# A change to a kernel

A Trainium2 kernel in raw Bass. Each change is traced through the code before it is run; then its result is given, and at the end why.

## The inputs

From the reference program:

~~~python
D_MODEL = 1024
BATCH = 1
SEQ = 1024
DEPTH = 1
D_CONV = 512
CONV_K = 3
N_HEADS = 8
HEAD_DIM = 64
D_ATTN = N_HEADS * HEAD_DIM
N_IDX_HEADS = 8
IDX_DIM = 64
TOPK_MAX = 256
Q_BLOCK = 128
N_BUCKETS = 32
MAX_EXACT = 16
MAX_DISTANCE = 128
D_FF = -(-8 * D_MODEL // (3 * 256)) * 256
EPS = 1e-6
PROJ_SIZES = (
    D_CONV, D_CONV, D_CONV,
    D_ATTN, HEAD_DIM, HEAD_DIM,
    N_IDX_HEADS * IDX_DIM, IDX_DIM,
    N_IDX_HEADS,
    D_MODEL, D_MODEL,
)
N_PROJ = int(sum(PROJ_SIZES))
PROJ_SPLITS = [int(v) for v in np.cumsum(PROJ_SIZES)[:-1]]
DEPTH_2 = 2
N_A = DEPTH_2 // 2
N_B = DEPTH_2 - N_A
EXPAND = 2
A_WIDTH = EXPAND * D_MODEL
POOL_WINDOWS = (2, 4, 8, 16)
N_POOL_GROUPS = len(POOL_WINDOWS)
GROUP_WIDTH = A_WIDTH // N_POOL_GROUPS
N_HEADS_2 = D_MODEL // HEAD_DIM
N_KV_HEADS = max(1, N_HEADS_2 // 8)
GQA_GROUPS = N_HEADS_2 // N_KV_HEADS
B_WIDTH = N_HEADS_2 * HEAD_DIM
WINDOW = 128
BLOCK = 128
NEG_INF = -1e30
_drawn_inputs = setup_inputs
def setup_inputs(seed=0):
    out = dict(first_inputs(seed))
    for name, value in second_inputs(seed + 1).items():
        if name != "x":
            out[name + "_2"] = value
    return out
def setup_inputs(seed=0):
    import zlib
    import numpy as np
    out = dict(_drawn_inputs(seed))
    spreads = {}
    factors = {'b_gate': 8.0,
     'g_ffn': 4.18,
     'g_final': 2.687,
     'norm_g_2': 4.14,
     'ada_b_2': 3.817,
     'a_scale_2': 3.036,
     'kv_norm_g_2': 8.0,
     'kv_ada_b_2': 8.0,
     'b_sinks_2': 37.023,
     'rel_bias_2': 3.197}
    for name, (base, spread) in spreads.items():
        noise = np.random.default_rng([zlib.crc32(name.encode()), seed]).standard_normal(out[name].shape)
        drawn = base * np.exp(spread * noise) if base else spread * noise
        out[name] = __import__('jax').numpy.asarray(drawn.astype(out[name].dtype))
    for name, factor in factors.items():
        out[name] = (out[name] * factor).astype(out[name].dtype)
    return out
~~~

## The kernel

This version passes the check below. Parts that the changes do not touch are left out, as marked.

~~~python
from contextlib import ExitStack
import numpy as np
import concourse.bass as bass
from concourse import mybir
F32 = mybir.dt.float32
FR = mybir.dt.float32r
ALU = mybir.AluOpType
ACT = mybir.ActivationFunctionType
AXX = mybir.AxisListType.X
S = 1024
NT = 8
DFF = 2816
# ... lines 13 to 15 left out
NEG = -1.0e30
# ... lines 17 to 19 left out
V_GMIX, V_GFFN, V_GFIN, V_NORM, V_ADAB, V_KVG, V_KVB, V_SCALE, V_GATE, V_CONV, V_C, V_FIN2 = (
    0, 8, 16, 24, 40, 88, 96, 112, 128, 144, 156, 164)
V_ALL = 172
class Tok:
    __slots__ = ("eng", "idx", "sem", "val", "needed")
    def __init__(self, eng=None, idx=None, sem=None, val=None):
        self.eng, self.idx, self.sem, self.val, self.needed = eng, idx, sem, val, False
class Later:
    def matmul(self, *a, **k):
        return lambda e: e.matmul(*a, **k)
    def transpose(self, *a, **k):
        return lambda e: e.transpose(*a, **k)
    def activation(self, *a, **k):
        return lambda e: e.activation(*a, **k)
    def tensor_tensor(self, *a, **k):
        return lambda e: e.tensor_tensor(*a, **k)
    def scalar_tensor_tensor(self, *a, **k):
        return lambda e: e.scalar_tensor_tensor(*a, **k)
    def tensor_scalar(self, *a, **k):
        return lambda e: e.tensor_scalar(*a, **k)
    def tensor_copy(self, *a, **k):
        return lambda e: e.tensor_copy(*a, **k)
    def reciprocal(self, *a, **k):
        return lambda e: e.reciprocal(*a, **k)
    def memset(self, *a, **k):
        return lambda e: e.memset(*a, **k)
    def affine_select(self, *a, **k):
        return lambda e: e.affine_select(*a, **k)
    def max(self, *a, **k):
        return lambda e: e.max(*a, **k)
    def match_replace(self, *a, **k):
        return lambda e: e.match_replace(*a, **k)
    def tensor_tensor_reduce(self, *a, **k):
        return lambda e: e.tensor_tensor_reduce(*a, **k)
    def tensor_reduce(self, *a, **k):
        return lambda e: e.tensor_reduce(*a, **k)
LATER = Later()
class Queues:
# ... lines 58 to 60 left out
    def op(self, eng, fn, *after):
        fn = fn(LATER)
        t = Tok(eng, len(self.q[eng]))
        self.q[eng].append((fn, flat(after), t, None))
        return t
    def load(self, out, in_, sem, *after, eng="sp"):
        self.dma[sem] = self.dma.get(sem, 0) + 16
        t = Tok(sem=sem, val=self.dma[sem])
        self.q[eng].append((lambda e: e.dma_start(out, in_), flat(after), t, sem))
        return t
    def last(self, *engs):
        return [self.q[e][-1][2] for e in engs if self.q[e]]
    def emit(self, nc, ctx):
# ... lines 74 to 79 left out
        for e, q in self.q.items():
            n = 0
            for _, _, t, sem in q:
                if sem is None and t.needed:
# ... lines 84 to 87 left out
        def run(e, name):
            seen = {}
            for fn, after, t, sem in self.q[name]:
# ... lines 91 to 95 left out
                if sem is not None:
# ... lines 97 to 106 left out
        def _(e):
            run(e, "pe")
        @block.scalar
        def _(e):
            run(e, "act")
        @block.vector
        def _(e):
            run(e, "dve")
        @block.gpsimd
        def _(e):
# ... lines 117 to 127 left out
class Slot:
    def __init__(self, t, name):
        self.t, self.name, self.free = t, name, []
class Ring:
    def __init__(self, slots):
        self.slots, self.n = slots, 0
    def take(self):
        s = self.slots[self.n % len(self.slots)]
        self.n += 1
        return s
class Net:
    def __init__(self, nc, A, out, consts, plan, mem):
        self.nc, self.A, self.out, self.C, self.plan, self.mem = nc, A, out, consts, plan, mem
        self.Q = Queues()
        self.units = []
        self.n_dma = self.n_split = 0
# ... lines 144 to 149 stand in the diff
            self.mem[key] = self.nc.alloc_sbuf_tensor_at(
                name, [parts, cols], dt, offset=BASE + tile * T + off)
        return self.mem[key]
    def main(self, name, i, dt=F32, cols=S, off=0):
        return self.at(name, MAIN + i, cols, dt, off)
    def dram(self, name, shape):
        if name not in self.mem:
            self.mem[name] = self.nc.dram_tensor(name, shape, F32)
        return self.mem[name].ap()
    def setup(self):
        self.raw = [Slot(self.at(f"raw{i}", i), f"raw{i}") for i in range(3)]
        self.wh = [Slot(self.at(f"wh{i}", 3 + i, dt=FR), f"wh{i}") for i in range(3)]
        self.wl = [Slot(self.at(f"wl{i}", 6 + i, dt=FR), f"wl{i}") for i in range(3)]
        self.tmp = Ring([Slot(self.at(f"tmp{i}", 10 + i), f"tmp{i}") for i in range(5)])
        if "ps" not in self.mem:
            self.mem["ps"] = [self.nc.alloc_psum_tensor(f"ps{i}", [128, S], F32) for i in range(4)]
        self.ps = Ring([Slot(t, f"ps{i}") for i, t in enumerate(self.mem["ps"])])
# ... lines 167 to 171 left out
        self.ident = small("ident", 128)
        self.ones = small("ones", 128)
        self.flip = small("flip", 128)
        self.vec = small("vec", V_ALL)
        self.mod = small("mod", 64)
        self.gs = small("gs", 24)
        self.iw = small("iw", 64)
        self.cact = small("cact", 8)
        self.r8 = small("r8", 16)
        self.eps = small("eps", 1)
        self.st = small("st", 128)
        self.m8 = small("m8", 16)
        self.sk = small("sk", 16)
        self.invc = small("invc", 16 * 4)
        assert o[0] <= T, o[0]
        self.oneh = self.at("oneh", 51, 384, parts=32)
# ... lines 188 to 203 stand in the diff
        v, h, lo = raw.t[:, 0:cols], wh.t[:, 0:cols], wl.t[:, 0:cols]
        a = self.Q.op("act", lambda e: e.activation(h, v, ACT.Copy), self.loaded[j], wh.free)
        eng = self.lo_eng
# ... lines 207 to 230 stand in the diff
        return [(lambda t: t[:, 0:nk * n].rearrange("p (k n) -> p k n", k=nk), src)]
    def gemm(self, unit, nk, n, acts, col0=0, m=128):
        wh, wl, toks = unit
        ps = self.ps.take()
        WH = wh.t[:, 0:nk * n].rearrange("p (k n) -> p k n", k=nk)
        WL = wl.t[:, 0:nk * n].rearrange("p (k n) -> p k n", k=nk)
        first = list(toks) + list(ps.free)
        ps.free = []
        for k in range(nk):
            hi, lo, atok = acts[k]
            wk, lk = WH[:, k, col0:col0 + m], WL[:, k, col0:col0 + m]
            seq = [(wk, hi, 0), (wk, hi, 1), (wk, lo, 0), (wk, lo, 1), (lk, hi, 0), (lk, hi, 1)]
            for i, (w, a, h) in enumerate(seq):
                o, r = ps.t[0:m, h * 512:h * 512 + 512], a[:, h * 512:h * 512 + 512]
                t = self.Q.op("pe", lambda e, o=o, w=w, r=r, s=(k == 0 and i < 2), z=(k == nk - 1 and i >= 4):
# ... lines 246 to 252 stand in the diff
                      a, after, free)
        return [a, b]
    def split_ps(self, src, hi, lo, *after, scale=1.0, free=()):
        a = self.Q.op("act", lambda e: e.activation(hi, src, ACT.Copy, scale=scale), after, free)
        b = self.Q.op("dve", lambda e: e.scalar_tensor_tensor(
            out=lo, in0=src, scalar=scale, in1=hi.bitcast(F32), op0=ALU.mult, op1=ALU.subtract), a, free)
        return [a, b]
    def prods(self, o, L, R, first, last, after):
        seq = [(L[0], R[0]), (L[0], R[1]), (L[1], R[0])]
        for i, (a, b) in enumerate(seq):
            t = self.Q.op("pe", lambda e, a=a, b=b, s=(first and i == 0), z=(last and i == 2):
                          e.matmul(o, a, b, start=s, stop=z), after if i == 0 else None)
        return t
    def rstd(self, X, xtok):
        Q = self.Q
# ... lines 268 to 282 left out
        ps = self.ps.take()
# ... lines 284 to 287 left out
        ps.free = []
        a = Q.op("act", lambda e: e.activation(self.r8[:, 0:8], ps.t[:, 0:8], ACT.Sqrt,
                                               bias=self.eps[:, 0:1], scale=1.0 / S), m, Q.last("dve"))
        r = Q.op("dve", lambda e: e.reciprocal(self.r8[:, 8:16], self.r8[:, 0:8]), a)
        ps.free = [a]
# ... lines 293 to 304 left out
        rb.free = []
        acc.free, dg.free = [m], [m2]
        return rb, m2
    def scaled(self, X, xtok, rb, rtok, g, hi, lo, free, shift=None):
        Q, toks = self.Q, []
        for j in range(NT):
            s = self.tmp.take()
            a = Q.op("dve", lambda e, j=j, s=s: e.scalar_tensor_tensor(
                out=s.t[:, :], in0=X[j][:, :], scalar=g(j), in1=rb.t[:, :], op0=ALU.mult, op1=ALU.mult),
                xtok[j], rtok, s.free)
            if shift is not None:
                a2 = Q.op("act", lambda e, j=j, s=s: e.activation(s.t[:, :], s.t[:, :], ACT.Identity,
# ... lines 317 to 323 stand in the diff
        return toks
    def acts(self, hi, lo, toks):
        return [(h, l, t) for h, l, t in zip(hi, lo, toks)]
    def build(self):
        Q, A = self.Q, self.A
        self.loaded, self.ready, self.n_w = {}, {}, 0
        self.setup()
        C = self.C
        c0 = [Q.load(self.ident[:, :], C["ident"], "c"), Q.load(self.flip[:, :], C["flip"], "c"), Q.load(self.oneh[:, :], C["oneh"], "c"),
              Q.load(self.rel[:, 0:8], A["rel_bias"], "c"), Q.load(self.rel[:, 8:24], A["rel_bias_2"], "c"),
# ... lines 334 to 339 left out
        for name, r in rows:
# ... lines 341 to 348 left out
            src = flatv.rearrange("(r p) -> r p", p=128)
# ... lines 350 to 358 left out
        X = [self.main(f"xt{j}", 16 + j) for j in range(NT)]
# ... lines 360 to 362 left out
        ps = self.ps.take()
# ... lines 364 to 366 left out
        vv = Q.op("dve", lambda e: e.tensor_copy(self.vec[:, :], ps.t[:, 0:V_ALL]), tv)
        ps.free = [vv]
        va.free = vb.free = [tv]
        vec = lambda base: (lambda j: self.vec[:, base + j:base + j + 1])
        ca = Q.op("act", lambda e: e.activation(self.cact[:, :], self.vec[:, V_C:V_C + 8], ACT.Silu), vv)
        ps = self.ps.take()
# ... lines 373 to 375 left out
        ps.free = [t]
# ... lines 377 to 380 left out
        hi = [self.main(f"ah{j}", j, FR) for j in range(NT)]
        lo = [self.main(f"al{j}", 8 + j, FR) for j in range(NT)]
# ... lines 383 to 385 left out
        qh = [self.main(f"qh{j}", 16 + j, FR) for j in range(4)]
        ql = [self.main(f"ql{j}", 20 + j, FR) for j in range(4)]
        KE, KO, LE, LO = (self.main(f"kp{i}", 24 + i, FR) for i in range(4))
# ... lines 389 to 392 left out
        ps, t = self.gemm(u, 8, 72, h, m=72)
        t = Q.op("act", lambda e, ps=ps: e.activation(kt[0:72, :], ps.t[0:72, :], ACT.Copy), t, dead)
        ps.free = [t]
        ktt = self.k_pads(kt, kt2, (KE, LE, KO, LO), [t, zz], "swap0", [])
        ps = self.ps.take()
# ... lines 398 to 405 left out
        ps.free = [t]
        iwt = t
        qt = []
# ... lines 409 to 414 left out
        smt = {}
# ... lines 416 to 419 left out
        SM = [SMt[:, off[b]:off[b + 1]] for b in range(NT)]
# ... lines 421 to 457 left out
        for j in range(4):
# ... lines 459 to 481 left out
            t2 = Q.op("act", lambda e, ps=ps, x3=x3: e.activation(x3.t[:, :], ps.t[:, :], ACT.Copy), t, x3.free)
# ... lines 483 to 489 left out
        for j in range(16):
# ... lines 491 to 493 left out
            t = Q.op("act", lambda e, ps=ps, g=g, j=j: e.activation(g.t[:, :], ps.t[:, :], ACT.Sigmoid,
                                                                   bias=vec(V_GATE)(j)), t, g.free, vv)
# ... lines 496 to 499 left out
        ps, t = self.gemm(u, 8, 128, h)
        t = Q.op("act", lambda e, ps=ps: e.activation(kt[:, :], ps.t[:, :], ACT.Copy), t, ktt)
        ps.free = [t]
        kvt = t
        ktt = self.k_pads(kt, kt2, (KE, LE, KO, LO), [t], "swap1", index_done)
        qt = []
        for j in range(4):
            u = self.unit(self.w8(W, C_Q + 128 * j))
            ps, t = self.gemm(u, 8, 128, h)
            s = self.tmp.take()
            t = Q.op("act", lambda e, ps=ps, s=s: e.activation(s.t[:, :], ps.t[:, :], ACT.Copy), t, s.free)
            ps.free = [t]
            t = self.split(s.t[:, :], qh[j][:, :], ql[j][:, :], t, free=index_done)
# ... lines 513 to 530 stand in the diff
        oh = [self.main(f"oh{j}", 8 + j, FR) for j in range(4)]
        ol = [self.main(f"ol{j}", 12 + j, FR) for j in range(4)]
        zz = self.zero_v([(VE, 64), (VLE, 64), (VO, 0), (VLO, 0)], projected)
# ... lines 534 to 601 stand in the diff
        ctk = []
        for j in range(4):
            s = self.tmp.take()
            t = Q.load(s.t[:, :], cv[j * 128:j * 128 + 128, :], "ld_" + s.name, s.free, cvt[j])
            t = self.split(s.t[:, :], ch[j][:, :], cl[j][:, :], t, free=attended)
            s.free = t
            ctk.append(t)
        mtile = [24 + j for j in range(12)] + [0, 1, 2, 3]
        mh = [self.main(f"mh{j}", mtile[j], FR) for j in range(8)]
# ... lines 611 to 613 left out
        for j in range(8):
# ... lines 615 to 621 left out
            t2 = Q.load(s2.t[:, :], gd_[1024 + j * 128:1024 + j * 128 + 128, :], "ld_" + s2.name, s2.free, gt[8 + j])
            t = Q.op("dve", lambda e, s=s, ya=ya: e.tensor_tensor(s.t[:, :], ya.t[:, :], s.t[:, :], ALU.mult), t, ta)
            ya.free = [t]
            t2 = Q.op("dve", lambda e, s2=s2, yb=yb: e.tensor_tensor(s2.t[:, :], yb.t[:, :], s2.t[:, :], ALU.mult), t2, tb)
# ... lines 626 to 634 left out
        X = [self.main(f"X{j}", 8 + j) for j in range(NT)]
# ... lines 636 to 645 left out
        hi = [self.main(f"bh{j}", 16 + j, FR) for j in range(NT)]
        lo = [self.main(f"bl{j}", 24 + j, FR) for j in range(NT)]
        gtile = [32, 33, 34, 35, 0, 1, 2, 3, 4, 5, 6, 7]
        self.G = Ring([Slot((self.main(f"gh{i}", gtile[i], FR), self.main(f"gl{i}", gtile[6 + i], FR)), f"g{i}")
                       for i in range(6)])
        rb, rtok = self.rstd(X, xtok)
        done = Q.last("pe")
        for s in self.G.slots:
# ... lines 654 to 659 stand in the diff
        for gi, gn in enumerate(groups):
            tiles = []
            for i in range(gn):
                f = base + i
                u = self.unit(self.w8(A["w_ffn_gate"][0], 128 * f))
                pg, tg = self.gemm(u, 8, 128, h)
                u = self.unit(self.w8(A["w_ffn_up"][0], 128 * f))
                pu, tu = self.gemm(u, 8, 128, h)
                tiles.append(self.glu(pg, tg, pu, tu))
                if i == 0 and pend is not None:
                    self.down(pend, A["w_ffn_down"][0], X, xtok)
# ... lines 671 to 676 stand in the diff
                out=X[j][:, :], in0=X[j][:, :], scalar=vec(V_GFIN)(j), in1=rb.t[:, :], op0=ALU.mult, op1=ALU.mult),
                xtok[j], rtok)]
        rb.free = xtok[7]
        rb, rtok = self.rstd(X, xtok)
        gs = lambda i: (lambda j: self.gs[:, 8 * i + j:8 * i + j + 1])
        md = lambda c: (lambda j: self.mod[:, c + j:c + j + 1])
        htok = self.scaled(X, xtok, rb, rtok, gs(0), hi, lo, Q.last("pe"), shift=md(0))
        h = self.acts(hi, lo, htok)
        Wi = A["a_w_in_2"][0]
        pend = None
        for g in range(4):
            pt = []
# ... lines 689 to 696 left out
            def gated(i, py, ty, pz, tz):
# ... lines 698 to 700 left out
                sc = vec(V_SCALE)(4 * g + i)
# ... lines 702 to 733 left out
        ps, t = self.gemm(u, 8, 128, h)
        t1 = Q.op("act", lambda e, ps=ps: e.activation(kx0[0:64, :], ps.t[0:64, :], ACT.Copy), t, pooled_done)
        t1 = Q.op("act", lambda e, ps=ps: e.activation(kx1[64:128, :], ps.t[64:128, :], ACT.Copy), t, pooled_done)
        ps.free = [t1]
# ... lines 738 to 740 left out
        ps, t = self.gemm(u, 8, 128, h)
        vtt = Q.op("act", lambda e, ps=ps: e.activation(vt_[:, :], ps.t[:, :], ACT.Copy), t, pooled_done)
        ps.free = [vtt]
# ... lines 744 to 748 left out
        qd = self.dram("qd", [2048, S])
        qdt = []
# ... lines 751 to 761 left out
        qz_done = [Q.last("pe", "dve", "act"), xst, htok]
        KP = [self.main(f"k2p{i}", 16 + i, FR) for i in range(4)]
        VP = [self.main(f"v2p{i}", 20 + i, FR) for i in range(4)]
        T2 = self.main("t2", 24, cols=2048)
        ptb = [(self.main(f"p2h{i}", 26 + i, FR), self.main(f"p2l{i}", 28 + i, FR)) for i in range(2)]
        ptf = [qz_done, qz_done]
        qtile = [30, 31, 35, 0]
        qb = [(self.main(f"q2h{i}", qtile[i], FR), self.main(f"q2l{i}", qtile[2 + i], FR)) for i in range(2)]
        qf = [qz_done, qz_done]
        otile = [5, 1, 2, 3, 6, 7, 8, 9, 10, 11, 12, 13, 14, 15, 32, 4]
        oh = [self.main(f"o2h{j}", otile[j], FR) for j in range(8)]
        ol = [self.main(f"o2l{j}", otile[8 + j], FR) for j in range(8)]
# ... lines 774 to 784 stand in the diff
                    sl = slice(half, half + 64)
                    kpt += self.split(kx[sl, :], H[sl, :], Lw[sl, :], kxt, zz, free=prev, eng="dve")
# ... lines 787 to 878 stand in the diff
        for j in range(8):
            u = self.unit(self.w8(A["b_w_out_2"][0], 128 * j))
            ps, t = self.gemm(u, 8, 128, self.acts(oh, ol, ott))
            xl = Q.load(X[j][:, :], xs[j * 128:j * 128 + 128, :], f"xs{j}", att_done, xst[j])
            t = Q.op("dve", lambda e, ps=ps, j=j: e.scalar_tensor_tensor(
                out=X[j][:, :], in0=ps.t[:, :], scalar=md(40)(j), in1=X[j][:, :], op0=ALU.mult, op1=ALU.add), t, xl)
            ps.free = [t]
            xtok.append([t])
# ... lines 887 to 891 left out
        rb.free = xtok[7]
        for i in range(NT):
            ps = self.ps.take()
            for j in range(NT):
                t = Q.op("pe", lambda e, i=i, j=j, ps=ps: e.transpose(
                    ps.t[:, j * 128:j * 128 + 128], X[j][:, i * 128:i * 128 + 128], self.ident[:, :]), xtok[j], ps.free)
            ps.free = []
            s = self.tmp.take()
            t = Q.op("act" if i % 2 else "dve", (lambda e, s=s, ps=ps: e.activation(s.t[:, :], ps.t[:, :], ACT.Copy)) if i % 2 else
# ... lines 901 to 906 stand in the diff
            ps = self.ps.take()
            for i in range(NT):
                t = self.Q.op("pe", lambda e, i=i, j=j, ps=ps: e.transpose(
                    ps.t[:, i * 128:i * 128 + 128], xn[i][0][:, j * 128:j * 128 + 128], self.ident[:, :]),
                    xn[i][1], ps.free, self.ctok)
            a = self.Q.op("act", lambda e, j=j, ps=ps: e.activation(X[j][:, :], ps.t[:, :], ACT.Copy), t, free)
            ps.free = [a]
            toks.append([a])
# ... lines 915 to 922 left out
    def k_pads(self, kt, kt2, pads, after, sem, free):
        KE, LE, KO, LO = pads
        d = self.Q.load(kt2[64:128, :], kt[0:64, :], sem, after)
# ... lines 926 to 928 left out
    def v_pads(self, src, pads, row, n, after):
        VE, VLE, VO, VLO = pads
        ps = self.ps.take()
# ... lines 932 to 936 left out
        for H, L, c in ((VE, VLE, 0), (VO, VLO, 64)):
# ... lines 938 to 942 left out
        ps.free = [t]
        return out
    def table(self, Tt, gd, h0, sem, after):
        Q = self.Q
        src = bass.AP(gd.tensor, gd.offset + h0 * 384, [[1, 128], [384, 8], [1, 256]])
        t = Q.load(Tt[:, :].rearrange("p (h c) -> p h c", h=8), src, sem, after)
# ... lines 949 to 960 left out
    def logits(self, q, K, b, Wd, after):
        ps = self.ps.take()
        c = slice(b * 128, b * 128 + 128)
        for s0 in range(0, Wd, 512):
            s1 = min(s0 + 512, Wd)
            t = self.prods(ps.t[:, s0:s1], (q[0][:, c], q[1][:, c]), (K[0][:, s0:s1], K[1][:, s0:s1]),
                           True, True, [after, ps.free])
        ps.free = []
        return ps, t
    def glu(self, pg, tg, pu, tu):
        Q = self.Q
        s = self.tmp.take()
        a = Q.op("act", lambda e: e.activation(s.t[:, :], pg.t[:, :], ACT.Silu), tg, s.free)
        pg.free = [a]
        a = Q.op("dve", lambda e: e.tensor_tensor(s.t[:, :], s.t[:, :], pu.t[:, :], ALU.mult), a, tu)
        pu.free = [a]
        g = self.G.take()
        t = self.split(s.t[:, :], g.t[0][:, :], g.t[1][:, :], a, free=g.free)
        s.free = t
        return g, t
    def pooled(self, ps, t, g):
        Q, w = self.Q, 2 << g
        u, a, b = self.tmp.take(), self.tmp.take(), self.tmp.take()
        tu = Q.op("act", lambda e: e.activation(u.t[:, :], ps.t[:, :], ACT.Copy), t, u.free)
        ps.free = [tu]
        src, t = u, tu
# ... lines 987 to 998 left out
        gs = self.G.take()
        t2 = self.split(u.t[:, :], gs.t[0][:, :], gs.t[1][:, :], t, free=gs.free)
        u.free, a.free, b.free = t2, [t], [t]
# ... lines 1002 to 1020 left out
        for g, _ in tiles:
# ... lines 1022 to 1043 left out
def kernel(**inputs):
# ... lines 1045 to 1047 left out
    arrays, A, C = {}, {}, {}
# ... lines 1049 to 1051 left out
        A[name] = nc.dram_tensor(f"in_{name}", a.shape, F32, kind="ExternalInput").ap()
    for name, a in constants().items():
        arrays[f"c_{name}"] = a
        C[name] = nc.dram_tensor(f"c_{name}", a.shape, F32, kind="ExternalInput").ap()
# ... lines 1056 to 1059 left out
~~~

## The check

Each version is built for the chip and then run in the instruction-level simulator with its race detector on. The run must end, and the outputs must be finite and agree with the reference within bounds. A version can fail by a data race, a semaphore race, a deadlock, NaN or inf, wrong values, a read of memory that it has not written, or a refusal by the build. The simulator fills memory that was never written with NaN and refuses most reads of bytes that still belong to an earlier tile.

## Change 1, to the kernel above

~~~diff
--- before.py
+++ after.py
@@ -144,6 +144,7 @@
         self.split_no = 0
         self.lo_eng = "pool"
         self.ahead = 3
+        self.ada_n = None
     def at(self, name, tile, cols=S, dt=F32, off=0, parts=128):
         key = (name, tile, dt)
         if key not in self.mem:
@@ -188,16 +189,14 @@
         self.rel = self.at("rel", 51, 24, off=1536, parts=32)
         self.gb = self.at("gbias", 51, 384, off=2048, parts=32)
     def issue_dma(self, j):
-        parts, kind, _ = self.plan[j]
+        parts, _ = self.plan[j]
         slot = self.raw[j % 3]
         for view, src in parts:
             t = self.Q.load(view(slot.t), src, f"raw{j % 3}", slot.free)
         slot.free = []
         self.loaded[j] = t
     def issue_split(self, j):
-        parts, kind, cols = self.plan[j]
-        if kind == "raw":
-            return
+        _, cols = self.plan[j]
         raw = self.raw[j % 3]
         wh, wl = self.wh[self.n_w % 3], self.wl[self.n_w % 3]
         self.n_w += 1
@@ -207,24 +206,21 @@
         b = self.Q.op(eng, lambda e: e.tensor_tensor(lo, v, h.bitcast(F32), ALU.subtract), a, wl.free)
         wh.free, wl.free, raw.free = [], [], [a, b]
         self.ready[j] = (wh, wl, [a, b])
-    def unit(self, parts, kind="split", cols=S):
-        self.units.append((parts, kind, cols))
+    def unit(self, parts, cols=S):
+        self.units.append((parts, cols))
         i = len(self.units) - 1
         if self.plan is None:
-            return (self.wh[0], self.wl[0], []) if kind == "split" else (self.raw[0], [])
+            return self.wh[0], self.wl[0], []
         while self.n_split < min(i + self.ahead, len(self.plan)) or self.n_dma < min(i + 4, len(self.plan)):
             if self.n_dma < len(self.plan) and self.n_dma < self.n_split + 3:
-                if not (self.plan[self.n_dma - 3][1] == "raw" and self.n_dma - 3 >= i) or self.n_dma < 3:
-                    self.issue_dma(self.n_dma)
-                    self.n_dma += 1
-                    continue
+                self.issue_dma(self.n_dma)
+                self.n_dma += 1
+                continue
             if self.n_split < min(i + self.ahead, self.n_dma):
                 self.issue_split(self.n_split)
                 self.n_split += 1
                 continue
             break
-        if kind == "raw":
-            return self.raw[i % 3], [self.loaded[i]]
         return self.ready[i]
     def w8(self, w, c0, n=128, k0=0, nk=8):
         src = w[k0:k0 + nk * 128, c0:c0 + n].rearrange("(k p) n -> p k n", p=128)
@@ -246,7 +242,38 @@
                               e.matmul(o, w, r, start=s, stop=z), first, atok if i == 0 else None)
                 first = []
         wh.free = wl.free = [t]
+        if self.ada_n is not None and self.ada_n < 64:
+            self.ada_step()
         return ps, t
+    def ada_start(self, bufs, free, ready):
+        self.ada = [Slot(t, f"ada{i}") for i, t in enumerate(bufs)]
+        for s in self.ada:
+            s.free = free
+        self.ada_n, self.ada_ready, self.adal = 0, ready, []
+        for c in range(len(bufs)):
+            self.ada_load(c)
+    def ada_load(self, c):
+        A = self.A
+        w, col = ((A["ada_w_2"][0], c), (A["ada_w_2"][1], c - 24), (A["kv_ada_w_2"], c - 48))[min(c // 24, 2)]
+        s = self.ada[c % len(self.ada)]
+        (view, src), = self.w8(w, 128 * col)
+        self.adal.append(self.Q.load(view(s.t), src, s.name, s.free))
+    def ada_step(self):
+        c = self.ada_n
+        self.ada_n += 1
+        s = self.ada[c % len(self.ada)]
+        ps = self.ps.take()
+        for k in range(8):
+            t = self.Q.op("pe", lambda e: e.matmul(
+                ps.t[:, 0:1], s.t[:, k * 128:k * 128 + 128], self.cact[:, k:k + 1], start=(k == 0), stop=(k == 7)),
+                self.adal[c], ps.free, self.ada_ready)
+        bias = self.vec[:, V_ADAB + c:V_ADAB + c + 1] if c < 48 else self.vec[:, V_KVB + c - 48:V_KVB + c - 47]
+        self.adat = self.Q.op("act", lambda e: e.activation(
+            self.mod[:, c:c + 1], ps.t[:, 0:1], ACT.Identity, bias=bias), t)
+        ps.free = [self.adat]
+        s.free = [t]
+        if c + len(self.ada) < 64:
+            self.ada_load(c + len(self.ada))
     def split(self, src, hi, lo, *after, free=(), eng=None):
         a = self.Q.op("act", lambda e: e.activation(hi, src, ACT.Copy), after, free)
         b = self.Q.op(eng or self.lo_eng, lambda e: e.tensor_tensor(lo, src, hi.bitcast(F32), ALU.subtract),
@@ -317,7 +344,7 @@
                                                                   bias=shift(j)), a)
             else:
                 a2 = a
-            t = self.split(s.t[:, :], hi[j][:, :], lo[j][:, :], a2, free=free)
+            t = self.split(s.t[:, :], hi[j][:, :], lo[j][:, :], a2, free=free, eng="pool" if j % 2 else "dve")
             s.free = t
             toks.append(t)
         rb.free = [a]
@@ -513,18 +540,6 @@
             s.free = t
             qt.append(t)
         projected = Q.last("pe")
-        mp = self.ps.take()
-        col = 0
-        for w, n in ((A["ada_w_2"][0], 24), (A["ada_w_2"][1], 24), (A["kv_ada_w_2"], 16)):
-            for c in range(n):
-                r, rt = self.unit(self.w8(w, 128 * c), kind="raw")
-                for k in range(8):
-                    mt = Q.op("pe", lambda e, r=r, k=k, col=col: e.matmul(
-                        mp.t[:, col:col + 1], r.t[:, k * 128:k * 128 + 128], self.cact[:, k:k + 1],
-                        start=(k == 0), stop=(k == 7)), rt, mp.free, ca)
-                mp.free = []
-                r.free = [mt]
-                col += 1
         VE, VO, VLE, VLO = (self.main(f"vp{i}", i, FR) for i in range(4))
         ptb = [(self.main(f"pth{i}", 4 + i, FR), self.main(f"ptl{i}", 6 + i, FR)) for i in range(2)]
         ptf = [projected, projected]
@@ -534,68 +549,84 @@
         vt = self.v_pads(kt, (VE, VLE, VO, VLO), 64, 64, [kvt, zz])
         T1 = self.main("t1", 34, cols=2048)
         t1t = self.table(T1, gd, 0, "t1", [gst, ktt, vt])
-        mt2 = Q.op("dve", lambda e: e.tensor_tensor(self.mod[:, 0:48], mp.t[:, 0:48], self.vec[:, V_ADAB:V_ADAB + 48],
-                                                    ALU.add), mt, vv)
-        mt2 = Q.op("dve", lambda e: e.tensor_tensor(self.mod[:, 48:64], mp.t[:, 48:64], self.vec[:, V_KVB:V_KVB + 16], ALU.add), mt2)
-        mp.free = [mt2]
-        for i, (sc, gv) in enumerate(((8, V_NORM), (32, V_NORM + 8), (56, V_KVG))):
-            gst_ = Q.op("dve", lambda e, i=i, sc=sc, gv=gv: e.scalar_tensor_tensor(
-                out=self.gs[:, 8 * i:8 * i + 8], in0=self.mod[:, sc:sc + 8], scalar=1.0,
-                in1=self.vec[:, gv:gv + 8], op0=ALU.add, op1=ALU.mult), mt2)
-        self.modtok = [mt2, gst_]
         ott = [[] for _ in range(4)]
-        n = 0
-        for b in range(NT):
+        t1s = []
+        for hd in range(8):
+            t1s.append(Q.op("dve", lambda e: e.tensor_scalar(
+                T1[:, hd * 256:hd * 256 + 256], T1[:, hd * 256:hd * 256 + 256], T1[:, hd * 256:hd * 256 + 1],
+                None, ALU.subtract), t1t))
+        items = [(b, hd) for b in range(NT) for hd in range(8)]
+        st = {}
+        def score(n):
+            b, hd = items[n]
             Wd = (b + 1) * 128
-            for j in range(4):
-                pts = []
-                for odd in range(2):
-                    hd = 2 * j + odd
-                    K = (KO, LO) if odd else (KE, LE)
-                    ps, t = self.logits((qh[j], ql[j]), K, b, Wd, [qt[j], ktt])
-                    L = self.tmp.take()
-                    t1 = T1[:, hd * 256:hd * 256 + 256]
-                    near = min(Wd, 256)
-                    t = Q.op("dve", lambda e, ps=ps, L=L, Wd=Wd, near=near, t1=t1: e.scalar_tensor_tensor(
-                        out=L.t[:, Wd - near:Wd], in0=ps.t[:, Wd - near:Wd], scalar=0.125, in1=t1[:, 256 - near:256],
-                        op0=ALU.mult, op1=ALU.add), t, L.free, t1t)
-                    if Wd > near:
-                        t = Q.op("dve", lambda e, ps=ps, L=L, Wd=Wd, near=near, t1=t1: e.tensor_scalar(
-                            L.t[:, 0:Wd - near], ps.t[:, 0:Wd - near], 0.125, t1[:, 0:1], ALU.mult, ALU.add))
-                    ps.free = [t]
-                    c = (n % 8) * 4
-                    n += 1
-                    mx, nm, sm, rs = (self.st[:, c + i:c + i + 1] for i in range(4))
-                    t = Q.op("dve", lambda e, b=b, L=L, Wd=Wd, mx=mx: e.tensor_tensor_reduce(
-                        L.t[:, 0:Wd], L.t[:, 0:Wd], SM[b], 1.0, -3.0e38, ALU.add, ALU.max, mx), t, smt[b])
-                    t = Q.op("dve", lambda e, mx=mx, nm=nm: e.tensor_scalar(nm, mx, -1.0, None, ALU.mult), t)
-                    t = Q.op("act", lambda e, L=L, Wd=Wd, nm=nm, sm=sm: e.activation(
-                        L.t[:, 0:Wd], L.t[:, 0:Wd], ACT.Exp, bias=nm, accum_out=sm), t)
-                    t = Q.op("dve", lambda e, rs=rs, sm=sm: e.reciprocal(rs, sm), t)
-                    t = Q.op("dve", lambda e, rs=rs, L=L, Wd=Wd: e.tensor_scalar(
-                        L.t[:, 0:Wd], L.t[:, 0:Wd], rs, None, ALU.mult), t)
-                    ps = self.ps.take()
-                    for i in range(b + 1):
-                        t = Q.op("pe", lambda e, i=i, ps=ps, L=L: e.transpose(
-                            ps.t[:, i * 128:i * 128 + 128], L.t[:, i * 128:i * 128 + 128], self.ident[:, :]), t, ps.free)
-                    L.free = [t]
-                    PH, PL = ptb[odd]
-                    t = self.split_ps(ps.t[:, 0:Wd], PH[:, 0:Wd], PL[:, 0:Wd], t, free=ptf[odd])
-                    ps.free = t[1:]
-                    pts.append((PH, PL, t))
-                po = self.ps.take()
-                for odd in range(2):
-                    V = (VO, VLO) if odd else (VE, VLE)
-                    PH, PL, pt = pts[odd]
-                    for i in range(b + 1):
-                        c = slice(i * 128, i * 128 + 128)
-                        t = self.prods(po.t[:, 0:128], (V[0][:, c], V[1][:, c]), (PH[:, c], PL[:, c]),
-                                       odd == 0 and i == 0, odd == 1 and i == b, [pt, po.free, vt])
-                    ptf[odd] = [t]
-                c = slice(b * 128, b * 128 + 128)
-                t = self.split_ps(po.t[:, 0:128], oh[j][:, c], ol[j][:, c], t, free=projected)
-                po.free = t[1:]
-                ott[j] += t
+            K = (KO, LO) if hd % 2 else (KE, LE)
+            j = hd // 2
+            st[n] = self.logits((qh[j], ql[j]), K, b, Wd, [qt[j], ktt])
+        def top(n):
+            b, hd = items[n]
+            Wd = (b + 1) * 128
+            ps, t = st[n]
+            L = self.tmp.take()
+            near = min(Wd, 256)
+            far = Wd - near
+            mf, mx, nm, sm, rs = (self.st[:, (n % 8) * 8 + i:(n % 8) * 8 + i + 1] for i in range(5))
+            if far:
+                f = Q.op("dve", lambda e: e.tensor_tensor_reduce(
+                    L.t[:, 0:far], ps.t[:, 0:far], SM[b][:, 0:far], 0.125, -3.0e38, ALU.add, ALU.max, mf),
+                    t, L.free, smt[b])
+            t = Q.op("dve", lambda e: e.scalar_tensor_tensor(
+                out=L.t[:, far:Wd], in0=ps.t[:, far:Wd], scalar=0.125,
+                in1=T1[:, hd * 256 + 256 - near:hd * 256 + 256], op0=ALU.mult, op1=ALU.add), t, L.free, t1s[hd])
+            ps.free = [t]
+            t = Q.op("dve", lambda e: e.tensor_tensor_reduce(
+                L.t[:, far:Wd], L.t[:, far:Wd], SM[b][:, far:Wd], 1.0, mf if far else -3.0e38,
+                ALU.add, ALU.max, mx), t, smt[b], [f] if far else None)
+            t = Q.op("dve", lambda e: e.tensor_scalar(nm, mx, -1.0, None, ALU.mult), t)
+            t = Q.op("act", lambda e: e.activation(L.t[:, 0:Wd], L.t[:, 0:Wd], ACT.Exp, bias=nm, accum_out=sm), t)
+            st[n] = (L, t, sm, rs)
+        def norm(n):
+            b, hd = items[n]
+            Wd = (b + 1) * 128
+            L, t, sm, rs = st[n]
+            t = Q.op("dve", lambda e: e.reciprocal(rs, sm), t)
+            t = Q.op("act", lambda e: e.activation(L.t[:, 0:Wd], L.t[:, 0:Wd], ACT.Copy, scale=rs), t)
+            st[n] = (L, t)
+        def turn(n):
+            b, hd = items[n]
+            L, t = st[n]
+            ps = self.ps.take()
+            for i in range(b + 1):
+                t = Q.op("pe", lambda e: e.transpose(
+                    ps.t[:, i * 128:i * 128 + 128], L.t[:, i * 128:i * 128 + 128], self.ident[:, :]), t, ps.free)
+            L.free = [t]
+            st[n] = (ps, t)
+        def turned(n):
+            b, hd = items[n]
+            Wd = (b + 1) * 128
+            ps, t = st[n]
+            PH, PL = ptb[hd % 2]
+            t = self.split_ps(ps.t[:, 0:Wd], PH[:, 0:Wd], PL[:, 0:Wd], t, free=ptf[hd % 2])
+            ps.free = t[1:]
+            st[n] = (PH, PL, t)
+        def values(n):
+            b, hd = items[n]
+            if hd % 2 == 0:
+                return
+            po = self.ps.take()
+            for odd in range(2):
+                V = (VO, VLO) if odd else (VE, VLE)
+                PH, PL, pt = st[n - 1 + odd]
+                for i in range(b + 1):
+                    c = slice(i * 128, i * 128 + 128)
+                    t = self.prods(po.t[:, 0:128], (V[0][:, c], V[1][:, c]), (PH[:, c], PL[:, c]),
+                                   odd == 0 and i == 0, odd == 1 and i == b, [pt, po.free, vt])
+                ptf[odd] = [t]
+            c, j = slice(b * 128, b * 128 + 128), hd // 2
+            t = self.split_ps(po.t[:, 0:128], oh[j][:, c], ol[j][:, c], t, free=projected)
+            po.free = t[1:]
+            ott[j] += t
+        self.pipeline(len(items), [(0, score), (3, values), (2, turn), (2, turned), (1, norm), (0, top)])
         attended = Q.last("pe", "dve", "act")
         ch = [self.main(f"ch{j}", 16 + j, FR) for j in range(4)]
         cl = [self.main(f"cl{j}", 20 + j, FR) for j in range(4)]
@@ -654,6 +685,8 @@
             s.free = done
         htok = self.scaled(X, xtok, rb, rtok, vec(V_GFFN), hi, lo, done)
         h = self.acts(hi, lo, htok)
+        self.G.slots = self.G.slots[0:5]
+        self.ada_start([self.main("ada0", 1), self.main("ada1", 7)], done, [ca, vv])
         groups = [4, 4, 4, 4, 4, 2]
         base = 0
         pend = None
@@ -671,6 +704,19 @@
             pend = (base * 128, tiles)
             base += gn
         self.down(pend, A["w_ffn_down"][0], X, xtok)
+        while self.ada_n < 64:
+            self.ada_step()
+        self.ada_n = None
+        for i, (sc, gv) in enumerate(((8, V_NORM), (32, V_NORM + 8), (56, V_KVG))):
+            gst_ = Q.op("dve", lambda e, i=i, sc=sc, gv=gv: e.scalar_tensor_tensor(
+                out=self.gs[:, 8 * i:8 * i + 8], in0=self.mod[:, sc:sc + 8], scalar=1.0,
+                in1=self.vec[:, gv:gv + 8], op0=ALU.add, op1=ALU.mult), self.adat)
+        self.modtok = [self.adat, gst_]
+        last = Q.last("pe")
+        self.G = Ring([Slot((self.main(f"gh{i}", gtile[i], FR), self.main(f"gl{i}", gtile[6 + i], FR)), f"g{i}")
+                       for i in range(6)])
+        for s in self.G.slots:
+            s.free = last
         rb, rtok = self.rstd(X, xtok)
         for j in range(8):
             xtok[j] = [Q.op("dve", lambda e, j=j, rb=rb: e.scalar_tensor_tensor(
@@ -774,11 +820,16 @@
         ott = [[] for _ in range(8)]
         zz = self.zero_pads([(KP[0], 64), (KP[1], 64), (KP[2], 0), (KP[3], 0)], qz_done)
         zv = self.zero_v([(VP[0], 64), (VP[1], 64), (VP[2], 0), (VP[3], 0)], qz_done)
-        n = 0
         prev = qz_done
-        for j in range(8):
+        items = [(j, hb, odd) for j in range(8) for hb in range(2) for odd in range(2)]
+        st, heads, pads = {}, {}, {}
+        def begin(n):
+            j, hb, odd = items[n]
+            if hb or odd:
+                return
             kvh = j // 4
             if j % 4 == 0:
+                prev = qz_done + Q.last("pe", "dve")
                 kx, kxt = ((kx0, [k0t, t1]), (kx1, [k1t, t1]))[kvh]
                 kpt = []
                 for half, (H, Lw) in ((0, (KP[0], KP[1])), (64, (KP[2], KP[3]))):
@@ -787,92 +838,117 @@
                 vpt = self.v_pads(vt_, VP, 64 * kvh, 128, [vtt, zv, prev])
                 t2t = self.table(T2, gd, 8 + 8 * kvh, f"t2{kvh}", [gst, prev])
                 T2v = T2[:, :].rearrange("p (h c) -> p h c", h=8)
-                t2t = Q.op("pool", lambda e, T2v=T2v: e.affine_select(
+                t2t = Q.op("pool", lambda e: e.affine_select(
                     out=T2v, in_=T2v, compare_op=ALU.is_ge, fill=NEG, base=128,
                     pattern=[[0, 8], [-1, 256]], channel_multiplier=1), t2t)
-                t2t = Q.op("pool", lambda e, T2v=T2v: e.affine_select(
+                t2t = Q.op("pool", lambda e: e.affine_select(
                     out=T2v, in_=T2v, compare_op=ALU.is_gt, fill=NEG, base=0,
                     pattern=[[0, 8], [1, 256]], channel_multiplier=-1), t2t)
+                pads[kvh] = (kpt, vpt, t2t)
             s = self.tmp.take()
             t = Q.load(s.t[:, :], qd[j * 128:j * 128 + 128, :], "ld_" + s.name, s.free, qdt[j])
             QH, QL = qb[j % 2]
             qt = self.split(s.t[:, :], QH[:, :], QL[:, :], t, free=qf[j % 2])
             s.free = qt
-            z = self.tmp.take()
-            zt = Q.load(z.t[:, :], qd[1024 + j * 128:1024 + j * 128 + 128, :], "ld_" + z.name, z.free, qdt[8 + j])
-            po = None
-            for hb in range(2):
-                pts = []
-                for odd in range(2):
-                    hl = (2 * j + odd) % 8
-                    K = (KP[2], KP[3]) if odd else (KP[0], KP[1])
-                    ps = self.ps.take()
-                    for i in range(4):
-                        blk = 4 * hb + i
-                        c = slice(blk * 128, blk * 128 + 128)
-                        if blk == 0:
-                            for w in range(2):
-                                t = self.prods(ps.t[:, w * 128:w * 128 + 128], (QH[:, c], QL[:, c]),
-                                               (K[0][:, 0:128], K[1][:, 0:128]), True, True, [qt, kpt, ps.free])
-                        else:
-                            k_ = slice(blk * 128 - 128, blk * 128 + 128)
-                            t = self.prods(ps.t[:, i * 256:i * 256 + 256], (QH[:, c], QL[:, c]),
-                                           (K[0][:, k_], K[1][:, k_]), True, True, [qt, kpt, ps.free])
-                    L = self.tmp.take()
-                    if L is z:
-                        L = self.tmp.take()
-                    L3 = L.t[:, :].rearrange("p (b c) -> p b c", b=4)
-                    t = Q.op("dve", lambda e, ps=ps, L3=L3, hl=hl: e.tensor_tensor(
-                        L3, ps.t[:, :].rearrange("p (b c) -> p b c", b=4),
-                        T2[:, hl * 256:hl * 256 + 256].unsqueeze(1).to_broadcast([128, 4, 256]), ALU.add), t, L.free, t2t)
-                    ps.free = [t]
-                    if hb == 0:
-                        t = Q.op("dve", lambda e, L=L: e.memset(L.t[:, 0:128], NEG), t)
-                    c = (n % 4) * 32
-                    n += 1
-                    mx, mm, sm, es, dn, rd = (self.st[:, c + 4 * i:c + 4 * i + 4] for i in range(6))
-                    sk = self.sk[:, 2 * j + odd:2 * j + odd + 1]
-                    t = Q.op("dve", lambda e, L3=L3, mx=mx: e.tensor_reduce(mx, L3, AXX, ALU.max), t)
-                    t = Q.op("dve", lambda e, mx=mx, mm=mm, sk=sk: e.tensor_scalar(mm, mx, sk, None, ALU.max), t)
-                    t2 = Q.op("dve", lambda e, mm=mm, es=es, sk=sk: e.tensor_scalar(es, mm, -1.0, sk, ALU.mult, ALU.add), t)
-                    t2 = Q.op("act", lambda e, es=es: e.activation(es, es, ACT.Exp), t2)
-                    t = Q.op("pool", lambda e, L3=L3, mm=mm: e.tensor_tensor(
-                        L3, L3, mm.unsqueeze(2).to_broadcast([128, 4, 256]), ALU.subtract), t)
-                    t = Q.op("act", lambda e, L=L: e.activation(L.t[:, :], L.t[:, :], ACT.Exp), t)
-                    t = Q.op("dve", lambda e, L3=L3, sm=sm: e.tensor_reduce(sm, L3, AXX, ALU.add), t)
-                    t = Q.op("dve", lambda e, sm=sm, es=es, dn=dn: e.tensor_tensor(dn, sm, es, ALU.add), t, t2)
-                    t = Q.op("dve", lambda e, dn=dn, rd=rd: e.reciprocal(rd, dn), t)
-                    t = Q.op("pool", lambda e, L3=L3, rd=rd: e.tensor_tensor(
-                        L3, L3, rd.unsqueeze(2).to_broadcast([128, 4, 256]), ALU.mult), t)
-                    ps = self.ps.take()
-                    for i in range(8):
-                        t = Q.op("pe", lambda e, i=i, ps=ps, L=L: e.transpose(
-                            ps.t[:, i * 128:i * 128 + 128], L.t[:, i * 128:i * 128 + 128], self.ident[:, :]), t, ps.free)
-                    L.free = [t]
-                    PH, PL = ptb[odd]
-                    t = self.split_ps(ps.t[:, :], PH[:, :], PL[:, :], t, free=ptf[odd])
-                    ps.free = t[1:]
-                    pts.append((PH, PL, t))
-                po = self.ps.take()
-                for i in range(4):
-                    blk = 4 * hb + i
-                    items = [(odd, w) for odd in range(2) for w in range(2) if not (blk == 0 and w == 0)]
-                    for x, (odd, w) in enumerate(items):
-                        V = (VP[2], VP[3]) if odd else (VP[0], VP[1])
-                        PH, PL, pt = pts[odd]
-                        sv = slice((blk - 1 + w) * 128, (blk + w) * 128)
-                        pc = slice(i * 256 + w * 128, i * 256 + w * 128 + 128)
-                        t = self.prods(po.t[:, i * 128:i * 128 + 128], (V[0][:, sv], V[1][:, sv]), (PH[:, pc], PL[:, pc]),
-                                       x == 0, x == len(items) - 1, [pt, po.free, vpt])
-                ptf = [[t], [t]]
-                hs = slice(hb * 512, hb * 512 + 512)
-                t = Q.op("dve", lambda e, z=z, po=po, hs=hs: e.tensor_tensor(z.t[:, hs], z.t[:, hs], po.t[:, 0:512], ALU.mult), t, zt)
-                po.free = [t]
-                t = self.split(z.t[:, hs], oh[j][:, hs], ol[j][:, hs], t, free=[qz_done, kpt if j == 7 else None])
-                ott[j] += t
-            z.free = t
-            qf[j % 2] = Q.last("pe")
-            prev = Q.last("pe", "dve")
+            heads[j] = (QH, QL, qt)
+        def score(n):
+            j, hb, odd = items[n]
+            QH, QL, qt = heads[j]
+            kpt = pads[j // 4][0]
+            K = (KP[2], KP[3]) if odd else (KP[0], KP[1])
+            ps = self.ps.take()
+            for i in range(4):
+                blk = 4 * hb + i
+                c = slice(blk * 128, blk * 128 + 128)
+                lo_ = max(blk - 1, 0)
+                k_ = slice(lo_ * 128, blk * 128 + 128)
+                o = i * 256 + (128 if blk == 0 else 0)
+                t = self.prods(ps.t[:, o:i * 256 + 256], (QH[:, c], QL[:, c]),
+                               (K[0][:, k_], K[1][:, k_]), True, True, [qt, kpt, ps.free])
+            st[n] = (ps, t)
+            if hb and odd:
+                qf[j % 2] = [t]
+        def top(n):
+            j, hb, odd = items[n]
+            ps, t = st[n]
+            hl = (2 * j + odd) % 8
+            L = self.att.take()
+            c = (n % 4) * 32
+            mm, nm, sm, es, rd = (self.st[:, c + 4 * i:c + 4 * i + 4] for i in range(5))
+            sk = self.sk[:, 2 * j + odd:2 * j + odd + 1]
+            zt = Q.op("pool", lambda e: e.memset(L.t[:, 0:128], 0.0), L.free) if hb == 0 else None
+            for i in range(4):
+                o = i * 256 + (128 if hb == 0 and i == 0 else 0)
+                e_ = i * 256 + 256
+                tt = Q.op("dve", lambda e: e.tensor_tensor_reduce(
+                    L.t[:, o:e_], ps.t[:, o:e_], T2[:, hl * 256 + o - i * 256:hl * 256 + 256], 1.0, sk,
+                    ALU.add, ALU.max, mm[:, i:i + 1]), t, L.free, pads[j // 4][2])
+            ps.free = [tt]
+            t = Q.op("dve", lambda e: e.tensor_scalar(nm, mm, -1.0, None, ALU.mult), tt)
+            for i in range(4):
+                o = i * 256 + (128 if hb == 0 and i == 0 else 0)
+                e_ = i * 256 + 256
+                t2 = Q.op("act", lambda e: e.activation(L.t[:, o:e_], L.t[:, o:e_], ACT.Exp,
+                                                        bias=nm[:, i:i + 1], accum_out=sm[:, i:i + 1]), t)
+            t = Q.op("act", lambda e: e.activation(es, nm, ACT.Exp, bias=sk), t)
+            st[n] = (L, [t2, t, zt], sm, es, rd)
+        def norm(n):
+            L, t, sm, es, rd = st[n]
+            t = Q.op("dve", lambda e: e.tensor_tensor(sm, sm, es, ALU.add), t)
+            t = Q.op("dve", lambda e: e.reciprocal(rd, sm), t)
+            L3 = L.t[:, :].rearrange("p (b c) -> p b c", b=4)
+            t = Q.op("pool", lambda e: e.tensor_tensor(
+                L3, L3, rd.unsqueeze(2).to_broadcast([128, 4, 256]), ALU.mult), t)
+            st[n] = (L, t)
+        def turn(n):
+            L, t = st[n]
+            ps = self.ps.take()
+            for i in range(8):
+                t = Q.op("pe", lambda e: e.transpose(
+                    ps.t[:, i * 128:i * 128 + 128], L.t[:, i * 128:i * 128 + 128], self.ident[:, :]), t, ps.free)
+            L.free = [t]
+            st[n] = (ps, t)
+        def turned(n):
+            odd = items[n][2]
+            ps, t = st[n]
+            PH, PL = ptb[odd]
+            t = self.split_ps(ps.t[:, :], PH[:, :], PL[:, :], t, free=ptf[odd])
+            ps.free = t[1:]
+            st[n] = (PH, PL, t)
+        def values(n):
+            j, hb, odd = items[n]
+            if not odd:
+                return
+            po = self.ps.take()
+            vpt = pads[j // 4][1]
+            for i in range(4):
+                blk = 4 * hb + i
+                terms = [(odd, w) for odd in range(2) for w in range(2) if not (blk == 0 and w == 0)]
+                for x, (odd, w) in enumerate(terms):
+                    V = (VP[2], VP[3]) if odd else (VP[0], VP[1])
+                    PH, PL, pt = st[n - 1 + odd]
+                    sv = slice((blk - 1 + w) * 128, (blk + w) * 128)
+                    pc = slice(i * 256 + w * 128, i * 256 + w * 128 + 128)
+                    t = self.prods(po.t[:, i * 128:i * 128 + 128], (V[0][:, sv], V[1][:, sv]), (PH[:, pc], PL[:, pc]),
+                                   x == 0, x == len(terms) - 1, [pt, po.free, vpt])
+            ptf[0] = ptf[1] = [t]
+            hs = slice(hb * 512, hb * 512 + 512)
+            if hb == 0:
+                z = self.tmp.take()
+                zt = Q.load(z.t[:, :], qd[1024 + j * 128:1024 + j * 128 + 128, :], "ld_" + z.name, z.free, qdt[8 + j])
+                heads["z"] = (z, zt)
+            z, zt = heads["z"]
+            t = Q.op("dve", lambda e: e.tensor_tensor(z.t[:, hs], z.t[:, hs], po.t[:, 0:512], ALU.mult), t, zt)
+            po.free = [t]
+            t = self.split(z.t[:, hs], oh[j][:, hs], ol[j][:, hs], t, free=[qz_done, pads[1][0] if j == 7 else None])
+            ott[j] += t
+            z.free = (z.free if hb else []) + t
+        self.att = Ring(self.tmp.slots[0:3])
+        self.tmp = Ring(self.tmp.slots[3:5])
+        for kv in (0, 4):
+            n0 = 4 * kv
+            self.pipeline(16, [(0, begin), (0, score), (3, values), (2, turn), (2, turned), (1, norm), (0, top)], n0)
+        self.tmp = Ring(self.att.slots + self.tmp.slots)
         att_done = Q.last("pe", "dve", "act", "pool")
         X = [self.main(f"Y{j}", 16 + j) for j in range(NT)]
         xtok = []
@@ -901,6 +977,11 @@
                      (lambda e, s=s, ps=ps: e.tensor_copy(s.t[:, :], ps.t[:, :])), t, s.free)
             ps.free = [t]
             s.free = [Q.load(self.out[0, i * 128:(i + 1) * 128, :], s.t[:, :], "st_" + s.name, t)]
+    def pipeline(self, n, stages, n0=0):
+        for s in range(n + max(lag for lag, _ in stages)):
+            for lag, f in stages:
+                if 0 <= s - lag < n:
+                    f(n0 + s - lag)
     def transposed(self, xn, X, free):
         toks = []
         for j in range(NT):
~~~

### Trace

1. Hunks in order.
 - `ada_n = None` is added.
 - The `raw` kind is removed from the unit plan, so `plan[j]` becomes a pair.
 - `gemm` calls `ada_step`, which uses buffers `ada0`/`ada1`, one PSUM slot per column, and `mod`.
 - `scaled` alternates its low half between pool and dve.
 - The 64-column `mp` block is removed.
 - First attention becomes a pipeline, subtracting T1 column 0 in place and using `st` columns in steps of 8.
 - The FFN runs with five G slots, then `gs` is computed and G is rebuilt.
 - Second attention is pipelined with `att` (3 slots) and `tmp` (2 slots).
 - `pipeline` is added.

2. Can the new lambdas without default arguments bind late? `op` does `fn = fn(LATER)` at once, so `k`, `i`, `ps` and `c` are evaluated at the call. The loop variables are therefore the current ones.

3. Unit plan. The DMA for j needs `self.n_dma < self.n_split + 3`, so split j-3 has been emitted and has set `raw.free = [a, b]`. Trip j=3 needs n_split ≥ 1. The deleted raw guard concerned only raw units, whose one printed caller is also deleted. Omitted callers that might pass `kind` cannot be seen.

4. Bytes of `ada0`/`ada1`. They sit on main tiles 1 and 7. G slot 5 used `gtile[5]` = 1 and `gtile[11]` = 7, and `self.G.slots[0:5]` drops exactly that slot. The first loads wait on `done`, the last PE token, which is what slot 5 waited on before. A DMA rather than ACT or Pool is now the first writer, but the old data's writers precede the PE reads that `done` covers.

5. Are five G slots enough? Group 0 takes slots 0-3. The first `glu` of group 1 takes slot 4, then `down` consumes group 0. Group 1 continues on 0, 1, 2, and group 2 begins on 3, already consumed by group 0's `down`. At most five are live, so the ring holds if the omitted end of `down` sets `free`, as the loop over `tiles` suggests.

6. The ada chain.
 - Load c=0 brings `ada0` to 16 and the step waits on `adal[0]`. Load 2 waits on `s.free = [t]`, the PE op that already waited for 16, so increments on one semaphore never overlap.
 - c=23 reads `ada_w_2[0]` column block 23, c=24 reads `[1]` block 0, c=48 reads `kv_ada_w_2` block 0, and c=63 reads block 15.
 - The bias for c=63 is column V_KVB+15 = 111, below V_SCALE = 112.
 - `[ca, vv]` orders `cact` and `vec`, and ACT inherits that through `t`.

7. PSUM in the FFN. `pg` takes slot 0, ada slot 1, `pu` slot 2, ada slot 3, and then `glu` frees 0 and 2. `ps.free = [self.adat]` frees each ada slot immediately. Nothing wraps onto an undrained product.

8. `mod` and `gs`. The `while` finishes 64 columns before `gst_` waits on the last `adat`; the same ACT queue wrote all the others. `scaled` reads `gs` behind `xtok[j]`, dve ops issued after `gst_`, and its ACT bias read of `mod` follows `a`. The rebuilt G waits on `last`, which covers the last ada matmul reading tiles 1 and 7.

9. `scaled` on dve: SBUF inputs, an SBUF `lo`, and `b` waits on `a`. This operand form already occurs with `eng="dve"` in the key split.

10. First attention arithmetic. T1's column 0 was the far bias, so subtracting it per row shifts every logit of that row equally, and softmax does not change. The output overlaps its own pointer scalar. The scalar is one value per partition, as the Trainium skill's VectorE page describes; that page does not spell out this aliasing.
 - The far op uses scale 0.125 with SM. If the scale covers the sum, a mask of 0 or -1e30 becomes 0 or -1.25e29, still an exp of zero. SM's construction is left out.
 - The near op starts from `mf` and waits on `[f]`. It takes an AP initial value where the older calls used a number; the Trainium skill does not say whether that operand is accepted.

11. First pipeline order. At step 4: score(4), values(1), turn(2), turned(2), norm(3), top(4). Is `ptb[0]` overwritten early? values(1) sets `ptf[0]` before turned(2) uses it. At most three PSUM takes (score, `po`, turn) lie between a score and its `top`, so four slots suffice. `top(5)` reuses L of item 0, whose turn was emitted at step 2. On the last trip, step 66, values(63) finds both turned results.

12. Statistics. `(n % 8) * 8` ends at 60. `rs` at n+8 is rewritten after dve waited in top(n+5) on the transpose that follows ACT's scaled copy. `nm` is protected by norm(n), which waits on exp(n).

13. Second attention, block 0. `score` writes columns 128:256 only, and `top` starts at `o = 128`, so unwritten PSUM columns 0:128 are never read. The pool memset fills L[:, 0:128] with zeros behind `L.free`. dve in `norm` waits on `zt` before pool multiplies, so all eight transposes read written data. With `sk` as initial value, `mm` includes the sink; `es` is exp(sk - mm), and the denominator is complete.

14. Rings there. `att` has three slots: top(3) reuses item 0's L after turn(0) at step 2. `tmp` has two: s0 on A; step 4 takes s1 on B and z0 on A; step 8 takes s2 on B and z1 on A. z0's last use, values(3) at step 6, precedes that. z3 takes B at step 16, then the second call starts on A. Each `z.free` accumulates both halves.

15. Key change at n=16. The first `pipeline` call drains fully, and `prev` takes the last pe and dve tokens before KP, VP and T2 are rewritten. `qf` is set at score(4j+3), ahead of begin for j+2. The j=7 output waits on `pads[1][0]`, as the old `kpt` did.

16. Could anything deadlock? Every wait names an operation already appended, so issue order is a valid order for all queues.

17. Weighing. No fault is established. The riskiest new access is the ada DMA into tiles 1 and 7, closed by dropping slot 5 and waiting on `done`. Residual doubt lies with the AP initial value of the reduce, SM's exact contents, and omitted users of `modtok` or `kind`. The forecast is a pass.

Verdict before the run: it passes the check (chance of passing: 80 in 100).

### Result

The version passed the check.

## Why change 1 passed

A near version failed with a data race:

~~~text
RaceCondition: Single-core race (core 0)
WRITE(gl1_203) without proper synchronization with prior op WRITE(ada0_212) that updates d_ada0 to 48, but this WRITE only waited on d_ada0 >= 32. The prior op is SDMA packets on HWDGE queue of SP (qSPDynamicHW) engines 0,1,2,3,4,5,6,7,8,9,10,11,12,13,14,15 (#144 on engine 0).
Prior Instruction I-567 :  SP DMACopy wait:S[s_pe]>=557 out=[dt.float32@ada0_212_set:[[1024, 128], [128, 8], [1, 128]]] in=[dt.float32@in_ada_w_2_set+512:[[3072, 128], [393216, 8], [1, 128]]] queue=qSPDynamicHW mode=Copy oob_is_err=True cce_op=AluOpType.bypass single_packet=False ant_dge_precooked=True  update:S[d_ada0]+=16
[cut]
~~~

From that version to this one:

~~~diff
--- before.py
+++ after.py
@@ -687,5 +687,5 @@
         h = self.acts(hi, lo, htok)
         self.G.slots = self.G.slots[0:5]
-        self.ada_start([self.main("ada0", 3), self.main("ada1", 7)], done, [ca, vv])
+        self.ada_start([self.main("ada0", 1), self.main("ada1", 7)], done, [ca, vv])
         groups = [4, 4, 4, 4, 4, 2]
         base = 0
@@ -877,6 +877,5 @@
             mm, nm, sm, es, rd = (self.st[:, c + 4 * i:c + 4 * i + 4] for i in range(5))
             sk = self.sk[:, 2 * j + odd:2 * j + odd + 1]
-            if hb == 0:
-                Q.op("pool", lambda e: e.memset(L.t[:, 0:128], 0.0), L.free)
+            zt = Q.op("pool", lambda e: e.memset(L.t[:, 0:128], 0.0), L.free) if hb == 0 else None
             for i in range(4):
                 o = i * 256 + (128 if hb == 0 and i == 0 else 0)
@@ -893,5 +892,5 @@
                                                         bias=nm[:, i:i + 1], accum_out=sm[:, i:i + 1]), t)
             t = Q.op("act", lambda e: e.activation(es, nm, ACT.Exp, bias=sk), t)
-            st[n] = (L, [t2, t], sm, es, rd)
+            st[n] = (L, [t2, t, zt], sm, es, rd)
         def norm(n):
             L, t, sm, es, rd = st[n]
~~~

The easiest place to break is where the streamed weight buffers sit. `gtile` = [32, 33, 34, 35, 0, 1, 2, 3, 4, 5, 6, 7] gives `gh5` tile 1 and `gl5` tile 7, while `gl1` is `gtile[7]`, tile 3. `self.G.slots = self.G.slots[0:5]` retires only slot 5, so tiles 1 and 7 are the two it frees, and `self.main("ada0", 1), self.main("ada1", 7)` uses exactly those. The initial loads wait on `done`; the rebuilt six-slot ring waits on `last`, taken after the 64th column.

The near version put `ada0` on tile 3, under the live `gl1`. The message names that pair. Loads c = 0, 2 and 4 raise `d_ada0` to 16, 32 and 48, and the source offset 512 is c = 4, 128 * 4. That load waits for the PE op that freed the buffer, but the split that writes `gl1` follows `g.free`, which knows nothing of `ada0`; it had waited only for 32. So load c = 4 and the `gl1` write were unordered on the same bytes.

The deciding rule comes from the code and the message: two names over one tile get only the waits the program gives them. The effect on a chip was not run.

The trace in hindsight. The forecast was right, and step 4 decided it: it matched tiles 1 and 7 to `gtile[5]` and `gtile[11]` and noted that slot 5 is dropped. Step 5's count of at most five live G slots and step 8's wait on `last` close the rest of that risk. The pass settles for the simulator the per-partition initial value of the reduce, the scalar inside its own output, and the omitted users of `kind` and `modtok`. SM's construction (step 10) and the end of `down` (step 5) rested on left-out lines.

To carry over. When a change places a new buffer by tile number on memory taken from a ring, compute the tiles of both halves of every slot still in use, and check that the slot removed is the one whose tiles are reused.
